# A change to a kernel

A Trainium2 kernel in raw Bass. Each change is traced through the code before it is run; then its result is given, and at the end why.

## The inputs

From the reference program:

~~~python
D_MODEL = 1024
BATCH = 1
SEQ = 512
DEPTH = 1
DEC_BATCH = 8
DEC_SEQ = 1
PAST_LEN = 4096
PAGE_SIZE = 128
A_GROUPS = 4
A_GROUP_W = 128
A_WIDTH = A_GROUPS * A_GROUP_W
CHUNK = 128
B_HEADS = 8
B_HEAD_DIM = 64
B_WIDTH = B_HEADS * B_HEAD_DIM
MOBA_BLOCK = 256
MOBA_TOPK = 3
Q_CHUNK = 8
MIX_WIDTH = A_WIDTH + B_WIDTH
IN_WIDTH = 3 * A_WIDTH + 4 * B_WIDTH
SPLIT_AT = (A_WIDTH, 2 * A_WIDTH, 3 * A_WIDTH, 3 * A_WIDTH + B_WIDTH,
            3 * A_WIDTH + 2 * B_WIDTH, 3 * A_WIDTH + 3 * B_WIDTH)
EPS = 1e-6
NEG = -1e30
kernel_name = "hymba_sgu_moba_alibi_step"
_drawn_inputs = setup_inputs
def setup_inputs(seed: int = 0) -> dict:
    key = jax.random.key(seed)
    ks = jax.random.split(key, 16)
    n_pages = PAST_LEN // PAGE_SIZE
    n_used = DEC_BATCH * n_pages
    n_phys = (n_used * 5 + 3) // 4
    perm = jax.random.permutation(ks[0], n_phys)
    page_table = perm[:n_used].reshape(DEC_BATCH, n_pages).astype(jnp.int32)
    nrm = jax.random.normal
    return {
        "x_prompt": nrm(ks[1], (BATCH, SEQ, D_MODEL), jnp.float32),
        "x_sample": nrm(ks[2], (DEC_BATCH, DEC_SEQ, D_MODEL), jnp.float32),
        "cache_k": nrm(ks[3], (DEPTH, n_phys, PAGE_SIZE, B_HEADS, B_HEAD_DIM), jnp.float32),
        "cache_v": nrm(ks[4], (DEPTH, n_phys, PAGE_SIZE, B_HEADS, B_HEAD_DIM), jnp.float32),
        "page_table": page_table,
        "g_pre": 1.0 + 0.05 * nrm(ks[5], (DEPTH, D_MODEL), jnp.float32),
        "w_in": nrm(ks[6], (DEPTH, D_MODEL, IN_WIDTH), jnp.float32) * D_MODEL ** -0.5,
        "sgu_gain": 1.0 + 0.05 * nrm(ks[7], (DEPTH, A_GROUPS, A_GROUP_W), jnp.float32),
        "sgu_w": nrm(ks[8], (DEPTH, A_GROUPS, CHUNK, CHUNK), jnp.float32) * CHUNK ** -0.5,
        "sgu_b": 1.0 + 0.1 * nrm(ks[9], (DEPTH, A_GROUPS, CHUNK), jnp.float32),
        "g_branch_a": 1.0 + 0.05 * nrm(ks[10], (DEPTH, A_WIDTH), jnp.float32),
        "g_branch_b": 1.0 + 0.05 * nrm(ks[11], (DEPTH, B_WIDTH), jnp.float32),
        "w_out": nrm(ks[12], (DEPTH, MIX_WIDTH, D_MODEL), jnp.float32) * MIX_WIDTH ** -0.5,
        "g_post": 1.0 + 0.05 * nrm(ks[13], (DEPTH, D_MODEL), jnp.float32),
    }
def setup_inputs(seed=0):
    import zlib
    import numpy as np
    out = dict(_drawn_inputs(seed))
    spreads = {}
    factors = {}
    for name, (base, spread) in spreads.items():
        noise = np.random.default_rng([zlib.crc32(name.encode()), seed]).standard_normal(out[name].shape)
        drawn = base * np.exp(spread * noise) if base else spread * noise
        out[name] = __import__('jax').numpy.asarray(drawn.astype(out[name].dtype))
    for name, factor in factors.items():
        out[name] = (out[name] * factor).astype(out[name].dtype)
    return out
~~~

## The kernel

This version passes the check below. Parts that the changes do not touch are left out, as marked.

~~~python
import concourse.bass as bass
import concourse.mybir as mybir
from contextlib import ExitStack
F32 = mybir.dt.float32
BF16 = mybir.dt.bfloat16
I32 = mybir.dt.int32
U32 = mybir.dt.uint32
ALU = mybir.AluOpType
ACT = mybir.ActivationFunctionType
AX = mybir.AxisListType
P = 128
D = 1024
KC = D // P
SEQ = 512
NT = SEQ // P
B = 8
H, HD = 8, 64
W = 512
G = 4
PAST = 4096
PAGE = 128
NPAGE = PAST // PAGE
BLK = 256
NB = PAST // BLK
TOP = 3
ROWS = PAGE // 2
EPS = 1e-6
SCALE = HD ** -0.5
NEG = -1e30
RING = 4096
SLOPES = [2.0 ** -(h + 1) for h in range(H)]
CHUNKS = ["q", "k", "v", "u", "va", "ga", "gb"]
COL = {"u": 0, "va": 1, "ga": 2, "q": 3, "k": 4, "v": 5, "gb": 6}
SP_HEADS = 6
def make_schedule():
    att = []
    pairs = [(h, i) for h in range(H) for i in range(NT)]
    for a in range(len(pairs) + 2):
        if a < len(pairs):
            att.append(("qk",) + pairs[a])
        if 1 <= a <= len(pairs):
            att.append(("ptr",) + pairs[a - 1])
        if a >= 2:
            att.append(("pv",) + pairs[a - 2])
    pre = [("wt",)] + [("xn", t) for t in range(NT)] + [("xs",)]
    out = []
    def chunk(c):
        steps = []
        name = CHUNKS[c]
        for t in range(NT):
            steps.append(("pj", c, t))
            if name == "k" and t >= 1:
                steps.append(("kt", t - 1))
            if name == "va" and t >= 1:
                steps.append(("sg", t - 1))
            if t == 0:
                steps.append(("spj", c))
            if t == 1:
                steps.append(("sfd", c))
            if t == 2 and name == "k":
                steps.append(("sn",))
        if name == "k":
            steps.append(("kt", NT - 1))
        if name == "va":
            steps.append(("sg", NT - 1))
        return steps
# ... lines 67 to 71 left out
        want = (i + 1) * len(att) // len(rest)
        prompt += att[n:want]
        n = want
    prompt += chunk(6)
    for t in range(NT):
        prompt += [("yt", t, 0), ("yt", t, 1)]
        if t >= 1:
            prompt += [("op", t - 1, 0), ("op", t - 1, 1)]
    prompt += [("op", NT - 1, 0), ("op", NT - 1, 1)]
    cost = {"pj": 7.2, "spj": 1.8, "sfd": 1.0, "kt": .3, "sg": .5, "qk": .6, "ptr": .2, "pv": .4,
            "op": 7.2, "yt": .3, "sn": 0.1}
    events = []
    T0, PERIOD = 8.0, PERIOD_US
    for b in range(B):
        t = T0 + PERIOD * b
        events.append((t, ("qb", b)))
        for n in range(NB):
            events.append((t + 17 + (PERIOD - 18) * (n + 1) / NB, ("km", b, n)))
        e = t + PERIOD
        events.append((e, ("dg", b)))
        for k, nm in enumerate(["gt", "bc"]):
            events.append((e + 2.5 + 3.0 * k, (nm, b)))
        events.append((e + 10, ("sr", b, 0)))
        for k, s in enumerate([("sr", b, 1), ("mt", b), ("mb", b), ("pvd", b)]):
            events.append((e + 15 + 3.0 * k, s))
    events = [(t if s[0] != "qb" or s[1] == 0 else t + 17, s) for t, s in events]
    events.sort(key=lambda x: x[0])
    now, res, k = 0.0, [], 0
    for s in prompt:
        while k < len(events) and events[k][0] <= now:
            res.append(events[k][1])
            k += 1
        res.append(s)
        now += cost[s[0]] + 0.0
    res += [s for _, s in events[k:]]
    first = res.index(("sfd", 0))
    early = [s for s in res[:first] if s[0] == "qb"]
    for s in early:
        res.remove(s)
    first = res.index(("sfd", 0))
    res[first + 1:first + 1] = early
    return pre + res + [("fin0",), ("fin1",), ("fin2",), ("fop", 0), ("ffd", 0), ("fop", 1), ("ffd", 1)]
PERIOD_US = 38.0
def hymba_kernel(nc, x_prompt, x_sample, cache_k, cache_v, page_table, g_pre, w_in, sgu_gain, sgu_w,
                 sgu_b, g_branch_a, g_branch_b, w_out, g_post,
                 y_prompt, y_sample, k_prompt, v_prompt, k_sample, v_sample, sgu_v_sample):
    SCHEDULE = make_schedule()
    pa_use, tp_use = {}, {}
    for s in SCHEDULE:
        if s[0] in ("pj", "sg", "qk", "op"):
            pa_use[s] = len(pa_use)
        if s[0] in ("kt", "ptr", "yt", "wt", "xs", "fin1"):
# ... lines 124 to 144 left out
    with ctx:
        def sb(name, shape, dt=F32):
            return ctx.enter_context(nc.sbuf_tensor(name, shape, dt))
        def pb(name):
            return ctx.enter_context(nc.psum_tensor(name, [P, 512], F32))
        def sem(name):
            return ctx.enter_context(nc.semaphore(name))
        K = sb("K", [P, NB, 2, W])
# ... lines 153 to 160 left out
        V = sb("V", [P, H * TOP, 2, HD])
        prod = sb("prod", [P, 4, TOP * 2 * HD])
        qb = sb("qb", [P, W])
# ... lines 164 to 166 left out
        ident = sb("ident", [P, P])
# ... lines 168 to 172 left out
        gpre = sb("gpre", [P, KC])
        gab = sb("gab", [P, KC])
# ... lines 175 to 208 left out
        selni = sb("selni", [1, H * TOP], I32)
# ... lines 210 to 217 left out
        MT = sb("MT", [H, B])
# ... lines 219 to 221 left out
        sn = sb("sn", [B, H])
# ... lines 223 to 226 left out
        PA = [pb("PA0"), pb("PA1")]
        TP = [pb("TP0"), pb("TP1")]
        PO = pb("PO")
        SM = pb("SM")
        KM = pb("KM")
        DC = pb("DC")
        s_xt = [sem(f"x_loaded{t}") for t in range(NT)]
        s_xs = sem("xs_loaded")
        s_w = [sem("w_loaded0"), sem("w_loaded1")]
        s_ws = sem("sgu_w_loaded")
        s_small = sem("small_loaded")
        s_gain = sem("gains_loaded")
        s_pt = sem("page_table_loaded")
        s_const = sem("constants_made")
        s_kidx = sem("k_index_made")
        s_k = [sem(f"k_block_loaded{n}") for n in range(NB)]
        s_km = sem("k_block_summed")
        s_v = sem("v_rows_loaded")
        s_store = sem("stored")
        s_dve = sem("dve_done")
        s_act = sem("act_done")
        s_pool = sem("pool_done")
        s_ms = sem("mean_square_ready")
# ... lines 250 to 253 left out
        tp_free = [sem("tp_free0"), sem("tp_free1")]
# ... lines 255 to 271 left out
        s_sel = sem("selection_ready")
        s_mul = sem("k_times_q_ready")
        s_red = sem("k_times_q_reduced")
# ... lines 275 to 294 left out
        WCH = len(CHUNKS) + 2
        krow_t = [yb[:, t, :] for t in range(NT)]
        def w_src(c):
            if c < len(CHUNKS):
                o = COL[CHUNKS[c]] * W
                return w_in_v[:, :, o:o + W]
            return w_out_v[:, :, (c - len(CHUNKS)) * W:(c - len(CHUNKS) + 1) * W]
        def wait_full(eng, full, n):
            eng.wait_ge(full[n % 2], n // 2 + 1)
        def wait_evac(eng, step):
            n = pa_use[step]
            eng.wait_ge(pa_free[n % 2], n // 2 + 1)
        def wait_tp_evac(eng, key):
            n = tp_use[key]
            eng.wait_ge(tp_free[n % 2], n // 2 + 1)
        def wait_free(eng, free, n):
            if n >= 2:
                eng.wait_ge(free[n % 2], n // 2)
        DCN = ["qb", "gt", "bc", "mt", "mb", "pvd"]
        dc_use, dc_order = {}, []
        for s in SCHEDULE:
            if s[0] in DCN or s[0] in ("sn", "fin0"):
                dc_use[s] = len(dc_use)
        def fetch_v(eng, b, heads, name):
            eng.wait_ge(s_sel, b + 1)
            if b > 0:
                eng.wait_ge(dc_full, dc_use[("pvd", b - 1)] + 1)
            for h in heads:
                regs = [eng.alloc_register(f"{name}{b}_{h}_{i}") for i in range(TOP * 2)]
                eng.load(regs, selpi[0:1, h * TOP * 2:(h + 1) * TOP * 2])
                for i in range(TOP * 2):
                    page = eng.snap(regs[i], min_val=0, max_val=n_phys - 1)
                    half = (i % 2) * ROWS
                    eng.dma_start(V[half:half + ROWS, h * TOP + i // 2, :, :],
                                  v_pages[bass.ds(page, 1), :, :, h * HD:(h + 1) * HD]
                                  .rearrange("a p r d -> p (a r) d")).then_inc(s_v, 16)
                for r in regs:
                    eng.free_register(r)
        @block.sync
        def _(sp):
            for t in range(NT):
                sp.dma_start(x_tile[t], x_rows[t].rearrange("p (a b) -> p a b", a=2)).then_inc(s_xt[t], 16)
            sp.dma_start(ws_rows, sgu_w.rearrange("l g t s -> t (l g) s")).then_inc(s_ws, 16)
            sp.dma_start(xs_sb, xs_rows).then_inc(s_xs, 16)
            sp.dma_start(wbuf[:, 0, :, :], w_src(0)).then_inc(s_w[0], 16)
            sp.dma_start(wbuf[:, 1, :, :], w_src(1)).then_inc(s_w[1], 16)
            for s in SCHEDULE:
                if (s[0] == "pj" and s[2] == NT - 1 and s[1] + 2 < WCH):
                    c = s[1] + 2
                    wait_full(sp, pa_full, pa_use[s])
                    sp.dma_start(wbuf[:, c % 2, :, :], w_src(c)).then_inc(s_w[c % 2], 16)
                if s[0] == "pj" and CHUNKS[s[1]] == "k":
                    t = s[2]
                    wait_evac(sp, s)
                    sp.dma_start(kp_rows[t], krow_t[t]).then_inc(s_krow_stored, 16)
                if s[0] == "pj" and CHUNKS[s[1]] == "v":
                    t = s[2]
                    wait_evac(sp, s)
                    sp.dma_start(vp_rows[t], v[:, t, :]).then_inc(s_vrow_stored, 16)
                if s[0] == "sfd" and CHUNKS[s[1]] in ("k", "v"):
                    sp.wait_ge(sm_free, 2 * s[1] + 2)
                    if CHUNKS[s[1]] == "k":
                        sp.dma_start(ks_rows, ks[:, :]).then_inc(s_krow_stored, 16)
                    else:
                        sp.dma_start(vs_rows, vs[:, :]).then_inc(s_vrow_stored, 16)
                if s[0] == "sfd" and CHUNKS[s[1]] == "va":
                    sp.wait_ge(s_vns, 1)
                    sp.dma_start(sv_rows, vns[:, :]).then_inc(s_vns_stored, 16)
                if s[0] == "bc":
                    fetch_v(sp, s[1], range(SP_HEADS), "vs")
                if s == ("pv", H - 1, NT - 1):
                    sp.wait_ge(s_ptused, H * NT)
                    for t in range(NT):
                        sp.dma_start(xres[t], x_rows[t].rearrange("p (a b) -> p a b", a=2)).then_inc(s_xres, 16)
                    sp.dma_start(gpost, g_post.broadcast_to([P, D])).then_inc(s_xres, 16)
                if s[0] == "op" and s[2] == 1:
                    t = s[1]
                    sp.wait_ge(s_yo, t + 1)
                    sp.dma_start(y_rows[t], xres[t].rearrange("p a b -> p (a b)")).then_inc(s_store, 16)
                if s == ("pvd", B - 1):
                    sp.wait_ge(dc_free, dc_use[s] + 1)
                    for j in range(4):
                        sp.dma_start(obs[:, :].rearrange("b (t j d) -> b t j d", t=2, j=4)[:, :, j, :],
                                     osb[32 * j:32 * j + 1, :, :].rearrange("a b (t d) -> a b t d", t=2)
                                     ).then_inc(s_obs, 16)
                    sp.dma_start(den[:, :], denr[:, :, :]).then_inc(s_obs, 16)
                    sp.dma_start(xs2_sb, xs_rows.rearrange("b (a c) -> b a c", a=4)).then_inc(s_obs, 16)
            sp.wait_ge(s_sout, 1)
            sp.dma_start(ys_rows.rearrange("b (a c) -> b a c", a=4), xs2_sb).then_inc(s_store, 16)
            sp.wait_ge(s_krow_stored, 16 * (NT + 1))
            sp.wait_ge(s_vns_stored, 16)
            sp.wait_ge(s_vrow_stored, 16 * (NT + 1))
            sp.wait_ge(s_store, 16 * (NT + 1))
        @block.gpsimd
        def _(pool):
            n_pool = [0]
            def link(ins):
                n_pool[0] += 1
                ins.then_inc(s_pool, 1)
                pool.wait_ge(s_pool, n_pool[0])
            pool.dma_start(ptb[:, :, :, :].rearrange("p b n j -> p (b n j)"),
                           page_table.rearrange("(a b) n -> a (b n)", a=1).broadcast_to([P, B * NPAGE])).then_inc(s_pt, 16)
            link(pool.iota(poff[:, :], [[0, 1]], base=0, channel_multiplier=1, allow_small_or_imprecise_dtypes=True))
            link(pool.tensor_scalar_add(poff[ROWS:P, :], poff[ROWS:P, :], -float(ROWS)))
# ... lines 399 to 404 left out
            def load_k(b, n):
                if b > 0:
                    pool.wait_ge(s_km, NB * (b - 1) + n + 1)
                pool.indirect_dma_start(K[:, n, :, :].rearrange("p r w -> p (r w)"), None, k_rows,
                                        bass.IndirectOffsetOnAxis(ap=kidx[:, b, n:n + 1], axis=0)
                                        ).then_inc(s_k[n], 16)
            for n in range(4):
                load_k(0, n)
            link(pool.memset(ident[:, :], 0.0))
            link(pool.affine_select(out=ident[:, :], in_=ident[:, :], compare_op=ALU.not_equal, fill=1.0,
                                    base=0, pattern=[[-1, P]], channel_multiplier=1))
            link(pool.memset(ones[:, :], 1.0))
            link(pool.memset(nhalf[:, :], -0.5))
            link(pool.memset(slid[:, :], 0.0))
            link(pool.memset(slid[:, 31:32], 1.0))
            link(pool.memset(hTs[:, :, :], 0.0))
            link(pool.memset(fold[:, :], 0.0))
            for j in range(4):
                link(pool.affine_select(out=fold[:, :], in_=fold[:, :], compare_op=ALU.not_equal, fill=1.0,
                                        base=-32 * j, pattern=[[-1, B]], channel_multiplier=1))
# ... lines 425 to 430 left out
            for h in range(H):
                link(pool.tensor_scalar(calibi[:, h, :], dist[:, :], SLOPES[h], None, ALU.mult))
                link(pool.memset(slope256[:, h:h + 1], SLOPES[h] * BLK))
            link(pool.iota(iota16[:, :], [[1, NB]], base=0, channel_multiplier=0,
                           allow_small_or_imprecise_dtypes=True))
            pool.wait_ge(s_ws, 16)
            for g in range(G):
                link(pool.affine_select(out=ws_rows[:, g, :], in_=ws_rows[:, g, :], compare_op=ALU.is_ge,
                                        fill=0.0, base=0, pattern=[[-1, P]], channel_multiplier=1))
            pool.wait_ge(s_small, 16 * 7)
            pool.memset(osb[:, :, :], 0.0).then_inc(s_const, 1)
            for n in range(4, NB):
                load_k(0, n)
            n_ms = [0]
            def make_rstd(rows, col, n=1):
                n_ms[0] += 1
                pool.wait_ge(s_ms, n_ms[0])
                at = slice(col, col + n)
                link(pool.tensor_scalar_add(rstd[0:rows, at], msum[0:rows, at], EPS))
                pool.tensor_tensor(rstd[0:rows, at], rstd[0:rows, at], nhalf[0:rows, 0:n], ALU.pow).then_inc(s_rs, 1)
            for s in SCHEDULE:
                if s[0] == "xn":
                    make_rstd(P, s[1])
                if s[0] == "xs":
                    make_rstd(B, 4)
                if s[0] == "pj" and CHUNKS[s[1]] == "va":
                    make_rstd(P, 8 + 4 * s[2], 4)
                if s[0] == "pj" and CHUNKS[s[1]] == "ga":
                    make_rstd(P, 24 + s[2])
                if s[0] == "pj" and CHUNKS[s[1]] == "gb":
# ... lines 461 to 463 left out
                if s[0] == "sfd" and CHUNKS[s[1]] == "ga":
                    make_rstd(B, 36)
                if s[0] == "op" and s[2] == 1:
                    make_rstd(P, 41 + 2 * s[1])
                if s[0] == "fin2":
                    make_rstd(B, 37)
                if s == ("ffd", 1):
                    make_rstd(B, 39)
                if s[0] == "bc":
                    b = s[1]
                    pool.wait_ge(s_sel, b + 1)
                    for h in range(H):
                        regs = [pool.alloc_register(f"n{b}_{h}_{i}") for i in range(TOP)]
                        pool.load(regs, selni[0:1, h * TOP:(h + 1) * TOP])
                        if 2 * b + h // 4 >= 1 and h % 4 == 0:
                            pool.wait_ge(s_red, 2 * b + h // 4)
                        for i in range(TOP):
                            n = pool.snap(regs[i], min_val=0, max_val=NB - 1)
                            last = pool.tensor_tensor(
                                prod[:, h % 4, i * 2 * HD:(i + 1) * 2 * HD].rearrange("p (r d) -> p r d", r=2),
                                K[:, bass.ds(n, 1), :, h * HD:(h + 1) * HD].rearrange("p a r d -> p (a r) d"),
                                qb[:, h * HD:(h + 1) * HD].unsqueeze(1).broadcast_to([P, 2, HD]), ALU.mult)
                        last.then_inc(s_mul, 1)
                        for r in regs:
                            pool.free_register(r)
                    if b + 1 < B:
                        pool.wait_ge(s_mul, H * (b + 1))
                        for n in range(NB):
                            load_k(b + 1, n)
        @block.tensor
        def _(pe):
            pe.wait_ge(s_const, 1)
            n_dc = [0]
            def dc_begin(s):
                if dc_use[s] >= 1:
                    pe.wait_ge(dc_free, dc_use[s])
            n_sm = [0]
            def sm_begin():
                if n_sm[0] >= 1:
                    pe.wait_ge(sm_free, n_sm[0])
                n_sm[0] += 1
            def sample_partials(w, src):
                for kc in range(KC):
                    j = kc % 4
                    last = pe.matmul(SM[32 * j:32 * j + 32, :], src[:, kc, :], w[:, kc, :],
                                     start=(kc < 4), stop=(kc >= 4), tile_position=(0, 32 * j))
                last.then_inc(sm_full, 1)
            for s in SCHEDULE:
                kind = s[0]
                if kind == "wt":
                    n = tp_use[s]
                    for g in range(G):
                        last = pe.transpose(TP[n % 2][:, g * P:(g + 1) * P], ws_rows[:, g, :], ident[:, :])
                    last.then_inc(tp_full[n % 2], 1)
                elif kind == "xn":
                    t = s[1]
                    pe.wait_ge(s_xn, t + 1)
                    for half in range(2):
                        n = tp_use[s + (half,)]
                        wait_free(pe, tp_free, n)
                        for i in range(4):
                            last = pe.transpose(TP[n % 2][:, i * P:(i + 1) * P],
                                                x_tile[t][:, half, i * P:(i + 1) * P], ident[:, :])
                        last.then_inc(tp_full[n % 2], 1)
                elif kind == "xs":
                    pe.wait_ge(s_xn, NT + 1)
                    n = tp_use[s]
                    wait_free(pe, tp_free, n)
                    for kc in range(KC):
                        last = pe.transpose(TP[n % 2][:, kc * B:(kc + 1) * B],
                                            xs_sb[:, kc * P:(kc + 1) * P], ident[0:B, 0:B])
                    last.then_inc(tp_full[n % 2], 1)
                elif kind == "pj":
                    c, t = s[1], s[2]
                    if t == 0:
                        pe.wait_ge(s_w[c % 2], 16 * (c // 2 + 1))
                        if c == 0:
                            for par in range(2):
                                last_n = max(tp_use[k] for k in tp_use if k[0] in ("xn", "xs") and tp_use[k] % 2 == par)
                                pe.wait_ge(tp_free[par], last_n // 2 + 1)
                    n = pa_use[s]
                    wait_free(pe, pa_free, n)
# ... lines 546 to 556 left out
                elif kind == "sfd":
                    sm_begin()
                    pe.matmul(SM[0:B, :], fold[:, :], spart[:, :], start=True, stop=True).then_inc(sm_full, 1)
                elif kind == "kt":
                    t = s[1]
                    wait_evac(pe, ("pj", 1, t))
                    n = tp_use[s]
                    wait_free(pe, tp_free, n)
                    for i in range(4):
                        last = pe.transpose(TP[n % 2][:, i * P:(i + 1) * P], krow_t[t][:, i * P:(i + 1) * P], ident[:, :])
# ... lines 567 to 576 left out
                elif kind == "qk":
                    h, i = s[1], s[2]
                    if (h, i) == (0, 0):
                        for t in (NT - 2, NT - 1):
                            n = tp_use[("kt", t)]
                            pe.wait_ge(tp_free[n % 2], n // 2 + 1)
                    n = pa_use[s]
                    wait_free(pe, pa_free, n)
# ... lines 585 to 588 left out
                elif kind == "ptr":
# ... lines 590 to 592 left out
                    n = tp_use[s]
                    wait_free(pe, tp_free, n)
                    for jt in range(i + 1):
                        last = pe.transpose(TP[n % 2][:, jt * P:(jt + 1) * P], pr[:, a % 2, jt * P:(jt + 1) * P], ident[:, :])
                    last.then_inc(tp_full[n % 2], 1)
                elif kind == "pv":
                    h, i = s[1], s[2]
                    a = h * NT + i
                    n = tp_use[("ptr", h, i)]
                    pe.wait_ge(tp_free[n % 2], n // 2 + 1)
                    if a == 0:
                        for t in (NT - 2, NT - 1):
                            wait_evac(pe, ("pj", 2, t))
                    if i == 0 and h >= 1:
                        pe.wait_ge(po_free, h)
# ... lines 608 to 611 left out
                elif kind == "yt":
# ... lines 613 to 615 left out
                    n = tp_use[s]
                    wait_free(pe, tp_free, n)
                    src = (ya if half == 0 else yb)
                    for i in range(4):
                        last = pe.transpose(TP[n % 2][:, i * P:(i + 1) * P], src[:, t, i * P:(i + 1) * P], ident[:, :])
                    last.then_inc(tp_full[n % 2], 1)
                elif kind == "op":
# ... lines 623 to 626 left out
                    if half == 0:
                        for hf in range(2):
                            n = tp_use[("yt", t, hf)]
                            pe.wait_ge(tp_free[n % 2], n // 2 + 1)
                    n = pa_use[s]
                    wait_free(pe, pa_free, n)
# ... lines 633 to 636 left out
                elif kind == "sn":
                    dc_begin(s)
                    pe.wait_ge(s_snr, 1)
                    pe.transpose(DC[0:H, 0:B], sn[:, :], ident[0:B, 0:B]).then_inc(dc_full, 1)
                elif kind == "qb":
                    b = s[1]
                    dc_begin(s)
                    pe.wait_ge(sm_free, 2)
                    pe.matmul(DC[:, :], ident[0:B, b:b + 1].broadcast_to([B, P]), qs[:, :],
                              start=True, stop=True).then_inc(dc_full, 1)
                elif kind == "km":
                    b, n = s[1], s[2]
# ... lines 649 to 657 left out
                elif kind == "gt":
                    dc_begin(s)
                    pe.wait_ge(s_gs, s[1] + 1)
                    pe.transpose(DC[0:H, 0:P], gsum[:, :], ident[:, :]).then_inc(dc_full, 1)
                elif kind == "bc":
                    dc_begin(s)
                    pe.wait_ge(s_spr, s[1] + 1)
                    pe.matmul(DC[:, 0:H * TOP * 3], ones[0:H, :], spread[:, :, :].rearrange("p a b -> p (a b)"),
                              start=True, stop=True).then_inc(dc_full, 1)
                elif kind == "mt":
                    dc_begin(s)
                    pe.wait_ge(s_mxr, s[1] + 1)
                    pe.transpose(DC[0:H, 0:P], mx[:, :], ident[:, :]).then_inc(dc_full, 1)
                elif kind == "mb":
                    dc_begin(s)
                    pe.wait_ge(s_dgm, s[1] + 1)
                    pe.matmul(DC[:, 0:H], ones[0:H, :], dgm[:, :], start=True, stop=True).then_inc(dc_full, 1)
                elif kind == "pvd":
                    b = s[1]
# ... lines 677 to 687 left out
                    pe.wait_ge(s_psm, b + 1)
                    pe.matmul(DC[0:1, 2 * HD:2 * HD + H], ones[:, 0:1], psm[:, :], start=True, stop=True).then_inc(dc_full, 1)
                elif kind == "fin0":
                    dc_begin(s)
                    pe.wait_ge(s_pnT, 1)
                    pe.transpose(DC[0:B, 0:H], pnT[:, :], ident[0:H, 0:H]).then_inc(dc_full, 1)
                elif kind == "fin2":
                    pe.wait_ge(s_fin, 1)
                    n = tp_use[s]
                    wait_free(pe, tp_free, n)
                    for kc in range(KC):
                        src = yas if kc < 4 else obs
                        last = pe.transpose(TP[n % 2][:, kc * B:(kc + 1) * B], src[:, (kc % 4) * P:(kc % 4 + 1) * P], ident[0:B, 0:B])
                    last.then_inc(tp_full[n % 2], 1)
                elif kind == "fop":
                    half = s[1]
                    if half == 0:
                        n = tp_use[("fin2",)]
                        pe.wait_ge(tp_free[n % 2], n // 2 + 1)
                    sm_begin()
                    sample_partials(wbuf[:, (len(CHUNKS) + half) % 2, :, :], hTs)
                elif kind == "ffd":
                    sm_begin()
                    pe.matmul(SM[0:B, :], fold[:, :], spart[:, :], start=True, stop=True).then_inc(sm_full, 1)
        @block.scalar
        def _(act):
            for dst, src in ((gpre[:, :], g_pre.rearrange("l (k p) -> p (l k)", p=P)),
                             (gab[:, 0:4], g_branch_a.rearrange("l (k p) -> p (l k)", p=P)),
                             (gab[:, 4:8], g_branch_b.rearrange("l (k p) -> p (l k)", p=P)),
                             (sgub[:, :], sgu_b.rearrange("l g t -> t (l g)")),
                             (w00[:, :], sgu_w[:, :, 0, 0].broadcast_to([B, G])),
                             (b00[:, :], sgu_b[:, :, 0].broadcast_to([B, G])),
                             (gain[:, :], sgu_gain.rearrange("l g c -> l (g c)").broadcast_to([P, W]))):
                act.dma_start(dst, src, allow_slow_non_contiguous=True).then_inc(s_small, 16)
            n_act = [0]
            def link(ins):
                n_act[0] += 1
                ins.then_inc(s_act, 1)
                act.wait_ge(s_act, n_act[0])
            squared = []
            def mean_square(src, rows, col, width, n, done, at=0):
                if squared and at == 0:
                    act.wait_ge(*squared[-1])
                squared.append((done, n))
                return act.activation(junk[0:rows, at:at + src.shape[-1]], src, ACT.Square,
                                      scale=float(width) ** -0.5, accum_out=msum[0:rows, col:col + 1])
            n_ms, n_sq = [0], [0]
            def mean_squares(src, rows, col, width):
                n_ms[0] += 1
                mean_square(src, rows, col, width, n_ms[0], s_ms).then_inc(s_ms, 1)
            def group_squares(src, rows, col):
                n_ms[0] += 1
                for g in range(G):
                    last = mean_square(src[:, g * P:(g + 1) * P], rows, col + g, P, n_ms[0], s_ms, at=g * P)
                last.then_inc(s_ms, 1)
            def half_square(src, rows, col):
                n_sq[0] += 1
                mean_square(src, rows, col, D, n_sq[0], s_sq).then_inc(s_sq, 1)
            for s in SCHEDULE:
                kind = s[0]
# ... lines 748 to 753 left out
                elif kind == "pj":
# ... lines 755 to 757 left out
                    if name == "va" and t >= 2:
                        wait_full(act, pa_full, pa_use[("sg", t - 2)])
                    if name == "ga" and t < 2:
                        wait_full(act, pa_full, pa_use[("sg", NT - 2 + t)])
                    if name in ("ga", "gb") and (name, t) not in (("ga", 0), ("ga", 1)):
                        act.wait_ge(s_ydone, (c - 5) * NT + t - 1)
                    wait_full(act, pa_full, n)
                    bank = PA[n % 2][:, :]
                    dst, fn, sc_ = {"q": (qT[:, t, :], ACT.Copy, SCALE), "k": (yb[:, t, :], ACT.Copy, 1.0),
# ... lines 767 to 769 left out
                                    "gb": (vn[:, t % 2, :], ACT.Silu, 1.0)}[name]
                    act.activation(dst, bank, fn, scale=sc_).then_inc(pa_free[n % 2], 1)
                    if name == "va":
                        act.wait_ge(pa_free[n % 2], n // 2 + 1)
                        group_squares(vn[:, t % 2, :], P, 8 + 4 * t)
                    if name == "ga":
                        wait_evac(act, ("sg", t))
                        mean_squares(ya[:, t, :], P, 24 + t, W)
                    if name == "gb":
                        act.wait_ge(po_free, H)
                        mean_squares(yb[:, t, :], P, 28 + t, W)
                elif kind == "sfd":
# ... lines 782 to 790 left out
                    dst, fn, sc_ = {"q": (qs, ACT.Copy, SCALE), "k": (ks, ACT.Copy, 1.0), "v": (vs, ACT.Copy, 1.0),
                                    "u": (yas, ACT.Gelu_apprx_tanh, 1.0), "va": (vns, ACT.Gelu_apprx_tanh, 1.0),
                                    "ga": (vns, ACT.Silu, 1.0), "gb": (ks, ACT.Silu, 1.0)}[name]
                    act.activation(dst[:, :], SM[0:B, :], fn, scale=sc_).then_inc(sm_free, 1)
                    if name == "va":
                        act.wait_ge(sm_free, 2 * c + 2)
# ... lines 797 to 805 left out
                elif kind == "ptr":
                    h, i = s[1], s[2]
                    a = h * NT + i
                    n = tp_use[s]
                    wait_full(act, tp_full, n)
                    if a >= 2:
                        act.wait_ge(s_ptused, a - 1)
                    act.copy(pT[:, a % 2, 0:i + 1, :], TP[n % 2][:, 0:(i + 1) * P].rearrange("p (j q) -> p j q", q=P)
                             ).then_inc(tp_free[n % 2], 1)
                elif kind == "bc":
                    fetch_v(act, s[1], range(SP_HEADS, H), "va")
                elif kind == "mb":
                    act.wait_ge(dc_free, dc_use[s] + 1)
                    act.activation(pex[:, :, :, :], sc[:, :, :, :], ACT.Exp).then_inc(s_pex, 1)
                elif kind == "op":
                    t, half = s[1], s[2]
                    n = pa_use[s]
                    wait_full(act, pa_full, n)
                    half_square(PA[n % 2][:, :], P, 40 + 2 * t + half)
                elif kind == "fin0":
# ... lines 826 to 831 left out
                elif kind == "ffd":
                    half = s[1]
                    act.wait_ge(sm_full, 2 * len(CHUNKS) + 2 * half + 2)
                    dst = (yas if half == 0 else obs)
                    act.copy(dst[:, :], SM[0:B, :]).then_inc(sm_free, 1)
                    act.wait_ge(sm_free, 2 * len(CHUNKS) + 2 * half + 2)
                    half_square(dst[:, :], B, 38 + half)
        @block.vector
        def _(dve):
            n_dve = [0]
            def link(ins):
                n_dve[0] += 1
                ins.then_inc(s_dve, 1)
                dve.wait_ge(s_dve, n_dve[0])
            n_rs = [0]
            def rstd_wait():
                n_rs[0] += 1
                dve.wait_ge(s_rs, n_rs[0])
            dve.wait_ge(s_const, 1)
            for s in SCHEDULE:
                kind = s[0]
                if kind == "wt":
                    n = tp_use[s]
                    wait_full(dve, tp_full, n)
                    dve.tensor_copy(wsT[:, :, :], TP[n % 2][:, :].rearrange("p (g t) -> p g t", g=G)
                                    ).then_inc(tp_free[n % 2], 1)
                elif kind == "xn":
                    t = s[1]
                    rstd_wait()
                    dve.tensor_scalar(x_tile[t], x_tile[t], rstd[:, t:t + 1], None, ALU.mult).then_inc(s_xn, 1)
                    for half in range(2):
                        n = tp_use[s + (half,)]
                        wait_full(dve, tp_full, n)
                        dve.tensor_tensor(hT[:, 4 * half:4 * half + 4, t * P:(t + 1) * P],
                                          TP[n % 2][:, :].rearrange("p (k q) -> p k q", k=4),
                                          gpre[:, 4 * half:4 * half + 4].unsqueeze(2).broadcast_to([P, 4, P]),
                                          ALU.mult).then_inc(tp_free[n % 2], 1)
                elif kind == "xs":
                    rstd_wait()
                    dve.tensor_scalar(xs_sb, xs_sb, rstd[0:B, 4:5], None, ALU.mult).then_inc(s_xn, 1)
                    n = tp_use[s]
                    wait_full(dve, tp_full, n)
                    dve.tensor_tensor(hTs[:, :, 0:B], TP[n % 2][:, 0:KC * B].rearrange("p (k b) -> p k b", k=KC),
                                      gpre[:, :].unsqueeze(2).broadcast_to([P, KC, B]),
                                      ALU.mult).then_inc(tp_free[n % 2], 1)
                elif kind == "pj":
                    c, t = s[1], s[2]
# ... lines 879 to 887 left out
                    if name in ("ga", "gb"):
                        rstd_wait()
                        y, col = (ya, 24 + t) if name == "ga" else (yb, 28 + t)
                        dve.scalar_tensor_tensor(out=y[:, t, :], in0=y[:, t, :], scalar=rstd[:, col:col + 1],
                                                 in1=vn[:, t % 2, :], op0=ALU.mult, op1=ALU.mult).then_inc(s_ydone, 1)
                elif kind in ("spj", "fop"):
                    c = s[1] if kind == "spj" else len(CHUNKS) + s[1]
                    dve.wait_ge(sm_full, 2 * c + 1)
                    dve.tensor_copy(spart[:, :], SM[:, :]).then_inc(sm_free, 1)
                elif kind == "sfd":
# ... lines 898 to 903 left out
                    if name == "va":
# ... lines 905 to 915 left out
                        link(last)
                        dve.tensor_tensor(yas[:, :], yas[:, :], obs[:, :], ALU.mult).then_inc(s_yas, 1)
                    if name == "ga":
                        rstd_wait()
                        link(dve.scalar_tensor_tensor(out=yas[:, :], in0=yas[:, :], scalar=rstd[0:B, 36:37],
                                                      in1=vns[:, :], op0=ALU.mult, op1=ALU.mult))
                elif kind == "kt":
# ... lines 923 to 925 left out
                    dve.tensor_copy(kT[:, :, t * P:(t + 1) * P], TP[n % 2][:, :].rearrange("p (f q) -> p f q", f=4)
                                    ).then_inc(tp_free[n % 2], 1)
                elif kind == "sg":
                    t = s[1]
# ... lines 930 to 936 left out
                elif kind == "qk":
# ... lines 938 to 940 left out
                    if a >= 2:
                        wait_full(dve, tp_full, tp_use[("ptr",) + divmod(a - 2, NT)])
                    wait_full(dve, pa_full, n)
                    m = (i + 1) * P
                    dve.scalar_tensor_tensor(out=pr[:, a % 2, 0:m], in0=alibi[:, SEQ - m:SEQ], scalar=SLOPES[h],
                                             in1=PA[n % 2][:, 0:m], op0=ALU.mult, op1=ALU.add).then_inc(pa_free[n % 2], 1)
                    dve.wait_ge(pa_free[n % 2], n // 2 + 1)
                    dve.tensor_reduce(smax[:, a % 2:a % 2 + 1], pr[:, a % 2, 0:m], AX.X, ALU.max,
                                      negate=True).then_inc(s_pmax, 1)
                elif kind == "pv" and s[2] == NT - 1:
                    h = s[1]
# ... lines 952 to 956 left out
                    dve.tensor_tensor(yb[:, :, h * HD:(h + 1) * HD], PO[:, 0:NT * HD].rearrange("p (t d) -> p t d", t=NT),
                                      rinv[:, :].unsqueeze(2).broadcast_to([P, NT, HD]), ALU.mult).then_inc(po_free, 1)
                elif kind == "yt":
                    t, half = s[1], s[2]
                    n = tp_use[s]
                    wait_full(dve, tp_full, n)
                    dve.tensor_tensor(hT[:, 4 * half:4 * half + 4, t * P:(t + 1) * P],
                                      TP[n % 2][:, :].rearrange("p (k q) -> p k q", k=4),
                                      gab[:, 4 * half:4 * half + 4].unsqueeze(2).broadcast_to([P, 4, P]),
                                      ALU.mult).then_inc(tp_free[n % 2], 1)
                elif kind == "op":
                    t, half = s[1], s[2]
# ... lines 969 to 973 left out
                    dve.tensor_tensor(stage[:, half, :], PA[n % 2][:, :], gpost[:, half * W:(half + 1) * W],
                                      ALU.mult).then_inc(pa_free[n % 2], 1)
                    if half == 1:
                        dve.tensor_tensor(msum[:, 41 + 2 * t:42 + 2 * t], msum[:, 40 + 2 * t:41 + 2 * t],
# ... lines 978 to 980 left out
                        dve.scalar_tensor_tensor(out=xres[t], in0=stage, scalar=rstd[:, 41 + 2 * t:42 + 2 * t],
                                                 in1=xres[t], op0=ALU.mult, op1=ALU.add).then_inc(s_yo, 1)
                elif kind == "sn":
                    dve.wait_ge(dc_full, dc_use[s] + 1)
                    dve.tensor_copy(snT[:, :], DC[0:H, 0:B]).then_inc(dc_free, 1)
                elif kind == "qb":
                    b = s[1]
                    if b >= 1:
                        dve.wait_ge(s_mul, H * b)
                    dve.wait_ge(dc_full, dc_use[s] + 1)
                    dve.tensor_copy(qb[:, :], DC[:, :]).then_inc(dc_free, 1)
# ... lines 992 to 1102 left out
_INS = ['x_prompt', 'x_sample', 'cache_k', 'cache_v', 'page_table', 'g_pre', 'w_in', 'sgu_gain', 'sgu_w',
        'sgu_b', 'g_branch_a', 'g_branch_b', 'w_out', 'g_post']
_OUTS = [(1, SEQ, D), (B, 1, D), (1, 1, SEQ, H, HD), (1, 1, SEQ, H, HD), (1, B, 1, H, HD), (1, B, 1, H, HD),
         (1, B, 1, W)]
def kernel(**inputs):
# ... lines 1108 to 1113 left out
    for name in _INS:
        a = _np.ascontiguousarray(inputs[name])
        arrays[f"in_{name}"] = a
        args.append(nc.dram_tensor(f"in_{name}", a.shape, _mybir.dt.from_np(a.dtype), kind="ExternalInput").ap())
    for i, shape in enumerate(_OUTS):
        args.append(nc.dram_tensor(f"out_{i}", shape, F32, kind="ExternalOutput").ap())
# ... lines 1120 to 1123 left out
~~~

## The check

Each version is built for the chip and then run in the instruction-level simulator with its race detector on. The run must end, and the outputs must be finite and agree with the reference within bounds. A version can fail by a data race, a semaphore race, a deadlock, NaN or inf, wrong values, a read of memory that it has not written, or a refusal by the build. The simulator fills memory that was never written with NaN and refuses most reads of bytes that still belong to an earlier tile.

## Change 1, to the kernel above

~~~diff
--- before.py
+++ after.py
@@ -42,7 +42,7 @@
             att.append(("ptr",) + pairs[a - 1])
         if a >= 2:
             att.append(("pv",) + pairs[a - 2])
-    pre = [("wt",)] + [("xn", t) for t in range(NT)] + [("xs",)]
+    pre = [("xn", t) for t in range(NT)] + [("wt",), ("xs",)]
     out = []
     def chunk(c):
         steps = []
@@ -78,31 +78,28 @@
         if t >= 1:
             prompt += [("op", t - 1, 0), ("op", t - 1, 1)]
     prompt += [("op", NT - 1, 0), ("op", NT - 1, 1)]
-    cost = {"pj": 7.2, "spj": 1.8, "sfd": 1.0, "kt": .3, "sg": .5, "qk": .6, "ptr": .2, "pv": .4,
-            "op": 7.2, "yt": .3, "sn": 0.1}
+    cost = {"pj": 7.0, "spj": 2.2, "sfd": 0.9, "kt": .3, "sg": .5, "qk": .5, "ptr": .2, "pv": .4, "sn": 0.1,
+            "op": 7.0, "yt": .3, "qb": .9, "km": .45, "dg": 0, "gt": .1, "bc": .1, "sr": 0, "mt": .1, "mb": .1,
+            "pvd": 3.0, "fv": 0}
     events = []
-    T0, PERIOD = 8.0, PERIOD_US
     for b in range(B):
-        t = T0 + PERIOD * b
-        events.append((t, ("qb", b)))
+        t = START_US + PERIOD_US * b
         for n in range(NB):
-            events.append((t + 17 + (PERIOD - 18) * (n + 1) / NB, ("km", b, n)))
-        e = t + PERIOD
-        events.append((e, ("dg", b)))
-        for k, nm in enumerate(["gt", "bc"]):
-            events.append((e + 2.5 + 3.0 * k, (nm, b)))
-        events.append((e + 10, ("sr", b, 0)))
-        for k, s in enumerate([("sr", b, 1), ("mt", b), ("mb", b), ("pvd", b)]):
-            events.append((e + 15 + 3.0 * k, s))
-    events = [(t if s[0] != "qb" or s[1] == 0 else t + 17, s) for t, s in events]
+            events.append((t + KM0 + (PERIOD_US - KM0) * (n + 1) / NB, ("km", b, n)))
+        e = t + PERIOD_US
+        chain = [(0, ("dg", b)), (2.0, ("gt", b)), (5.0, ("bc", b)), (7, ("fv", b, 0)), (10, ("sr", b, 0)),
+                 (14, ("fv", b, 1)), (15, ("sr", b, 1)), (18, ("mt", b)), (21, ("mb", b)), (PVD, ("pvd", b))]
+        events += [(e + dt, s) for dt, s in chain]
+        events.append((START_US if b == 0 else t + 16.5, ("qb", b)))
     events.sort(key=lambda x: x[0])
     now, res, k = 0.0, [], 0
     for s in prompt:
         while k < len(events) and events[k][0] <= now:
             res.append(events[k][1])
+            now += cost[events[k][1][0]]
             k += 1
         res.append(s)
-        now += cost[s[0]] + 0.0
+        now += cost[s[0]]
     res += [s for _, s in events[k:]]
     first = res.index(("sfd", 0))
     early = [s for s in res[:first] if s[0] == "qb"]
@@ -111,7 +108,8 @@
     first = res.index(("sfd", 0))
     res[first + 1:first + 1] = early
     return pre + res + [("fin0",), ("fin1",), ("fin2",), ("fop", 0), ("ffd", 0), ("fop", 1), ("ffd", 1)]
-PERIOD_US = 38.0
+START_US, PERIOD_US = 8.0, 44.0
+KM0, PVD = 20.0, 34.0
 def hymba_kernel(nc, x_prompt, x_sample, cache_k, cache_v, page_table, g_pre, w_in, sgu_gain, sgu_w,
                  sgu_b, g_branch_a, g_branch_b, w_out, g_post,
                  y_prompt, y_sample, k_prompt, v_prompt, k_sample, v_sample, sgu_v_sample):
@@ -234,9 +232,11 @@
         s_xs = sem("xs_loaded")
         s_w = [sem("w_loaded0"), sem("w_loaded1")]
         s_ws = sem("sgu_w_loaded")
+        s_gpre = sem("g_pre_loaded")
         s_small = sem("small_loaded")
         s_gain = sem("gains_loaded")
         s_pt = sem("page_table_loaded")
+        s_ident = sem("identity_made")
         s_const = sem("constants_made")
         s_kidx = sem("k_index_made")
         s_k = [sem(f"k_block_loaded{n}") for n in range(NB)]
@@ -411,8 +411,8 @@
             for n in range(4):
                 load_k(0, n)
             link(pool.memset(ident[:, :], 0.0))
-            link(pool.affine_select(out=ident[:, :], in_=ident[:, :], compare_op=ALU.not_equal, fill=1.0,
-                                    base=0, pattern=[[-1, P]], channel_multiplier=1))
+            pool.affine_select(out=ident[:, :], in_=ident[:, :], compare_op=ALU.not_equal, fill=1.0,
+                               base=0, pattern=[[-1, P]], channel_multiplier=1).then_inc(s_ident, 1)
             link(pool.memset(ones[:, :], 1.0))
             link(pool.memset(nhalf[:, :], -0.5))
             link(pool.memset(slid[:, :], 0.0))
@@ -437,7 +437,7 @@
             for g in range(G):
                 link(pool.affine_select(out=ws_rows[:, g, :], in_=ws_rows[:, g, :], compare_op=ALU.is_ge,
                                         fill=0.0, base=0, pattern=[[-1, P]], channel_multiplier=1))
-            pool.wait_ge(s_small, 16 * 7)
+            pool.wait_ge(s_small, 16 * 6)
             pool.memset(osb[:, :, :], 0.0).then_inc(s_const, 1)
             for n in range(4, NB):
                 load_k(0, n)
@@ -448,6 +448,21 @@
                 at = slice(col, col + n)
                 link(pool.tensor_scalar_add(rstd[0:rows, at], msum[0:rows, at], EPS))
                 pool.tensor_tensor(rstd[0:rows, at], rstd[0:rows, at], nhalf[0:rows, 0:n], ALU.pow).then_inc(s_rs, 1)
+            def k_times_q(b, heads):
+                if b >= 1:
+                    pool.wait_ge(s_red, 2 * b + heads[0] // 4)
+                for h in heads:
+                    regs = [pool.alloc_register(f"n{b}_{h}_{i}") for i in range(TOP)]
+                    pool.load(regs, selni[0:1, h * TOP:(h + 1) * TOP])
+                    for i in range(TOP):
+                        n = pool.snap(regs[i], min_val=0, max_val=NB - 1)
+                        last = pool.tensor_tensor(
+                            prod[:, h % 4, i * 2 * HD:(i + 1) * 2 * HD].rearrange("p (r d) -> p r d", r=2),
+                            K[:, bass.ds(n, 1), :, h * HD:(h + 1) * HD].rearrange("p a r d -> p (a r) d"),
+                            qb[:, h * HD:(h + 1) * HD].unsqueeze(1).broadcast_to([P, 2, HD]), ALU.mult)
+                    last.then_inc(s_mul, 1)
+                    for r in regs:
+                        pool.free_register(r)
             for s in SCHEDULE:
                 if s[0] == "xn":
                     make_rstd(P, s[1])
@@ -470,29 +485,19 @@
                 if s == ("ffd", 1):
                     make_rstd(B, 39)
                 if s[0] == "bc":
+                    pool.wait_ge(s_sel, s[1] + 1)
+                    k_times_q(s[1], range(4))
+                if s[0] == "sr" and s[2] == 0:
                     b = s[1]
-                    pool.wait_ge(s_sel, b + 1)
-                    for h in range(H):
-                        regs = [pool.alloc_register(f"n{b}_{h}_{i}") for i in range(TOP)]
-                        pool.load(regs, selni[0:1, h * TOP:(h + 1) * TOP])
-                        if 2 * b + h // 4 >= 1 and h % 4 == 0:
-                            pool.wait_ge(s_red, 2 * b + h // 4)
-                        for i in range(TOP):
-                            n = pool.snap(regs[i], min_val=0, max_val=NB - 1)
-                            last = pool.tensor_tensor(
-                                prod[:, h % 4, i * 2 * HD:(i + 1) * 2 * HD].rearrange("p (r d) -> p r d", r=2),
-                                K[:, bass.ds(n, 1), :, h * HD:(h + 1) * HD].rearrange("p a r d -> p (a r) d"),
-                                qb[:, h * HD:(h + 1) * HD].unsqueeze(1).broadcast_to([P, 2, HD]), ALU.mult)
-                        last.then_inc(s_mul, 1)
-                        for r in regs:
-                            pool.free_register(r)
+                    pool.wait_ge(s_red, 2 * b + 1)
+                    k_times_q(b, range(4, H))
                     if b + 1 < B:
                         pool.wait_ge(s_mul, H * (b + 1))
                         for n in range(NB):
                             load_k(b + 1, n)
         @block.tensor
         def _(pe):
-            pe.wait_ge(s_const, 1)
+            pe.wait_ge(s_ident, 1)
             n_dc = [0]
             def dc_begin(s):
                 if dc_use[s] >= 1:
@@ -512,6 +517,8 @@
                 kind = s[0]
                 if kind == "wt":
                     n = tp_use[s]
+                    pe.wait_ge(s_const, 1)
+                    wait_free(pe, tp_free, n)
                     for g in range(G):
                         last = pe.transpose(TP[n % 2][:, g * P:(g + 1) * P], ws_rows[:, g, :], ident[:, :])
                     last.then_inc(tp_full[n % 2], 1)
@@ -711,8 +718,9 @@
                     pe.matmul(SM[0:B, :], fold[:, :], spart[:, :], start=True, stop=True).then_inc(sm_full, 1)
         @block.scalar
         def _(act):
-            for dst, src in ((gpre[:, :], g_pre.rearrange("l (k p) -> p (l k)", p=P)),
-                             (gab[:, 0:4], g_branch_a.rearrange("l (k p) -> p (l k)", p=P)),
+            act.dma_start(gpre[:, :], g_pre.rearrange("l (k p) -> p (l k)", p=P),
+                          allow_slow_non_contiguous=True).then_inc(s_gpre, 16)
+            for dst, src in ((gab[:, 0:4], g_branch_a.rearrange("l (k p) -> p (l k)", p=P)),
                              (gab[:, 4:8], g_branch_b.rearrange("l (k p) -> p (l k)", p=P)),
                              (sgub[:, :], sgu_b.rearrange("l g t -> t (l g)")),
                              (w00[:, :], sgu_w[:, :, 0, 0].broadcast_to([B, G])),
@@ -812,8 +820,8 @@
                         act.wait_ge(s_ptused, a - 1)
                     act.copy(pT[:, a % 2, 0:i + 1, :], TP[n % 2][:, 0:(i + 1) * P].rearrange("p (j q) -> p j q", q=P)
                              ).then_inc(tp_free[n % 2], 1)
-                elif kind == "bc":
-                    fetch_v(act, s[1], range(SP_HEADS, H), "va")
+                elif kind == "fv":
+                    fetch_v(act, s[1], range(SP_HEADS + s[2], SP_HEADS + s[2] + 1), "va")
                 elif kind == "mb":
                     act.wait_ge(dc_free, dc_use[s] + 1)
                     act.activation(pex[:, :, :, :], sc[:, :, :, :], ACT.Exp).then_inc(s_pex, 1)
@@ -847,10 +855,10 @@
             def rstd_wait():
                 n_rs[0] += 1
                 dve.wait_ge(s_rs, n_rs[0])
-            dve.wait_ge(s_const, 1)
             for s in SCHEDULE:
                 kind = s[0]
                 if kind == "wt":
+                    dve.wait_ge(s_const, 1)
                     n = tp_use[s]
                     wait_full(dve, tp_full, n)
                     dve.tensor_copy(wsT[:, :, :], TP[n % 2][:, :].rearrange("p (g t) -> p g t", g=G)
@@ -862,6 +870,8 @@
                     for half in range(2):
                         n = tp_use[s + (half,)]
                         wait_full(dve, tp_full, n)
+                        if t == 0 and half == 0:
+                            dve.wait_ge(s_gpre, 16)
                         dve.tensor_tensor(hT[:, 4 * half:4 * half + 4, t * P:(t + 1) * P],
                                           TP[n % 2][:, :].rearrange("p (k q) -> p k q", k=4),
                                           gpre[:, 4 * half:4 * half + 4].unsqueeze(2).broadcast_to([P, 4, P]),
~~~

### Trace

1. The hunks, in order.
 - `pre`: `("wt",)` moves after the four `xn`; this renumbers TP slots.
 - `cost` and events: period 44, `KM0` 20, `PVD` 34, new steps `("fv", b, 0)` and `("fv", b, 1)`, and event cost added to `now`.
 - New semaphores `s_gpre` and `s_ident`.
 - Pool: the `ident` select increments `s_ident` instead of being linked; the `s_small` wait drops from 112 to 96.
 - Pool: `k_times_q`, four heads at `bc` and four at `sr 0`, touching `prod`, `selni`, `K`, `qb`, `s_red`, `s_mul`.
 - PE: its first wait is `s_ident`; `wt` waits for `s_const` and a free TP bank.
 - ACT: `gpre` load on `s_gpre`; V rows for heads 6 and 7 fetched at two `fv` steps.
 - DVE: the `s_const` wait moves into `wt`; an `s_gpre` wait comes before the first `hT` write.

2. TP numbering. The eight `xn` halves take 0..7, `wt` 8, `xs` 9. `wt` on PE: `wait_free(pe, tp_free, n)` with n=8 waits `tp_free[0] >= 4`; DVE frees 0, 2, 4, 6, which makes 4. `xs` waits `tp_free[1] >= 4`, met by 1, 3, 5, 7. DVE walks the same order, and its `wait_full` for n=8 needs `tp_full[0] >= 5`, the fifth use of that bank. The lines that fill `tp_use` are partly left out; the printed use `tp_use[s + (half,)]` fits a count in schedule order.

3. Does the first projection still see all of `hT`? At `c == 0` PE takes the maximum over `xn` and `xs` keys per parity. Even gives 6, so `tp_free[0] >= 4`; odd gives 9, so `tp_free[1] >= 5`. These cover every `hT` and `hTs` multiply.

4. `wsT` loses something there: with `wt` at 0, the old even wait (n=8, value 5) also lay past it. Now value 4 does not include the `wt` copy. Can `sg` read `wsT` early? The next TP use is `("kt", 0)`, n=10, and its `wait_free` demands `tp_free[0] >= 5`, which is exactly the increment of the `wt` copy. `kt` belongs to chunk 1 and `sg` to chunk 4, on the same PE stream, so the `wsT` write is waited for.

5. `ident`. The memset is linked, so the select reads finished data; the select then increments `s_ident`, and PE waits for 1 before any transpose. `link` counts only its own calls, so `n_pool` and `s_pool` stay equal. Any DVE read of `ident` in unprinted lines would come after a `tp_full` wait whose PE producer follows the `s_ident` wait.

6. The other constants. `fold`, `ones`, `slid` and the masked `ws_rows` are read by PE at `wt` or later, behind `pe.wait_ge(s_const, 1)`. `hTs` is cleared by Pool and written by DVE at `xs`, which follows the moved `s_const` wait. `nhalf` is Pool's own and linked.

7. DVE before `s_const`: `xn` touches `x_tile`, `rstd`, TP, `hT` and `gpre`. `rstd` is behind `s_rs`. `x_tile` is behind the chain ACT square, `s_ms`, Pool, `s_rs`. `gpre` formerly came through `s_small` and `s_const`; now `dve.wait_ge(s_gpre, 16)` precedes the first read, and 16 is the full increment that the Trainium skill's DMA page requires. Later reads, `xs` included, follow on the same engine.

8. Small loads: the list now holds `gab` twice, `sgub`, `w00`, `b00` and `gain`, so 6 × 16 = 96. The wait matches and is reachable. No other `s_small` wait is printed.

9. Pool's split. At b=0, `bc` runs heads 0..3 with no `s_red` wait; there is no earlier batch whose products in `prod` are still to be reduced. `sr 0` waits `s_red >= 1`, then heads 4..7 overwrite the four `prod` slots. At b=3, `bc` waits 6 and `sr 0` waits 7; at b=7, 14 and 15. These are the former values `2 * b + h // 4`. `s_mul` still rises by 8 per batch, and `load_k(b + 1, n)` still waits `H * (b + 1)`. `selni` is read for heads 4..7 later than before: can DVE rewrite it first? DVE's `qb` step for b+1 waits `s_mul >= H * (b + 1)`, and `qb(b+1)` comes before `bc(b+1)`.

10. Does the split deadlock? DVE's `sr 0` needs the first four products, issued at `bc`; Pool's second half then needs that reduction; `sr 1` needs the second half, issued one step earlier. The DVE `sr` body is left out. `qb(b+1)` at e+16.5 follows `sr 0` at e+10, so its `s_mul` wait points backward.

11. Event order after batch b ends at e: `dg` 0, `gt` 2, `bc` 5, `fv0` 7, `sr0` 10, `fv1` 14, `sr1` 15, `qb(b+1)` 16.5, `mt` 18, `mb` 21, first `km(b+1)` 21.5, `pvd` 34 (after block 8 at 33.5), block 15 at 44, then `dg(b+1)` at 44. That tie is exact, and the stable sort keeps `km` ahead, being appended earlier. `dc_use` is built from the same list that PE and DVE follow, so DC counts agree.

12. `sn` against the first batch: `sn` is reached near now = 64, while `mt(0)` is at 70, so `snT` exists in stream order before `mt`. All event and prompt kinds, `fv` included, have a `cost` entry. Only `qb(0)` is early enough to be moved behind `sfd 0`.

13. V rows. SP fetches 6 heads at `bc`; ACT fetches head 6 at `fv0` and head 7 at `fv1`, so 48 transfers per batch remain. Each call waits `s_sel >= b + 1` and the previous `pvd` on `dc_full`, so V is free. Is `selpi` rewritten before ACT's later load? `bc(b+1)` lies after `pvd(b)`, and `pvd` consumes the rows those loads fetch; its wait lines are left out. Both `fv` steps precede `pvd` in every batch, including the last.

14. Weighing: no printed line shows a fault. The riskiest accesses are the `sg` read of `wsT`, closed by the `kt` wait `tp_free[0] >= 5`, and the later Pool reads of `selni`, closed by `dve.wait_ge(s_mul, H * b)` at `qb`. Residual risk lies in left-out lines that might rely on the old event order. The forecast is a pass.

Verdict before the run: it passes the check (chance of passing: 83 in 100).

### Result

The version passed the check.

## Why change 1 passed

A near version deadlocked:

~~~text
DeadlockException: Deadlock detected!
simulate(): machine quiescent with 16 timeline(s) still parked — deadlock:
  Core 0: DVE waits for PL, PL waits for DVE.
  Core 0: DVE is stuck at I-9039 (TensorScalarPtr, kernel.py:888): rstd_ready (Sem138) is 6 and must be >= 7. PL I-4192 (TensorTensor, kernel.py:450) would add 1, but comes 61 instructions after I-9965, where PL is stuck; 18 more instructions would add to it.
  Core 0: PL is stuck at I-9965 (FusedRegOps, just before kernel.py:482): k_times_q_reduced (Sem169) is 6 and must be >= 7. DVE I-904
~~~

From that version to this one:

~~~diff
--- before.py
+++ after.py
@@ -449,4 +449,19 @@
                 link(pool.tensor_scalar_add(rstd[0:rows, at], msum[0:rows, at], EPS))
                 pool.tensor_tensor(rstd[0:rows, at], rstd[0:rows, at], nhalf[0:rows, 0:n], ALU.pow).then_inc(s_rs, 1)
+            def k_times_q(b, heads):
+                if b >= 1:
+                    pool.wait_ge(s_red, 2 * b + heads[0] // 4)
+                for h in heads:
+                    regs = [pool.alloc_register(f"n{b}_{h}_{i}") for i in range(TOP)]
+                    pool.load(regs, selni[0:1, h * TOP:(h + 1) * TOP])
+                    for i in range(TOP):
+                        n = pool.snap(regs[i], min_val=0, max_val=NB - 1)
+                        last = pool.tensor_tensor(
+                            prod[:, h % 4, i * 2 * HD:(i + 1) * 2 * HD].rearrange("p (r d) -> p r d", r=2),
+                            K[:, bass.ds(n, 1), :, h * HD:(h + 1) * HD].rearrange("p a r d -> p (a r) d"),
+                            qb[:, h * HD:(h + 1) * HD].unsqueeze(1).broadcast_to([P, 2, HD]), ALU.mult)
+                    last.then_inc(s_mul, 1)
+                    for r in regs:
+                        pool.free_register(r)
             for s in SCHEDULE:
                 if s[0] == "xn":
@@ -471,20 +486,10 @@
                     make_rstd(B, 39)
                 if s[0] == "bc":
+                    pool.wait_ge(s_sel, s[1] + 1)
+                    k_times_q(s[1], range(4))
+                if s[0] == "sr" and s[2] == 0:
                     b = s[1]
-                    pool.wait_ge(s_sel, b + 1)
-                    for h in range(H):
-                        regs = [pool.alloc_register(f"n{b}_{h}_{i}") for i in range(TOP)]
-                        pool.load(regs, selni[0:1, h * TOP:(h + 1) * TOP])
-                        if 2 * b + h // 4 >= 1 and h % 4 == 0:
-                            pool.wait_ge(s_red, 2 * b + h // 4)
-                        for i in range(TOP):
-                            n = pool.snap(regs[i], min_val=0, max_val=NB - 1)
-                            last = pool.tensor_tensor(
-                                prod[:, h % 4, i * 2 * HD:(i + 1) * 2 * HD].rearrange("p (r d) -> p r d", r=2),
-                                K[:, bass.ds(n, 1), :, h * HD:(h + 1) * HD].rearrange("p a r d -> p (a r) d"),
-                                qb[:, h * HD:(h + 1) * HD].unsqueeze(1).broadcast_to([P, 2, HD]), ALU.mult)
-                        last.then_inc(s_mul, 1)
-                        for r in regs:
-                            pool.free_register(r)
+                    pool.wait_ge(s_red, 2 * b + 1)
+                    k_times_q(b, range(4, H))
                     if b + 1 < B:
                         pool.wait_ge(s_mul, H * (b + 1))
~~~

The risky place is Pool's forward wait on `s_red`. Pool and DVE walk one `SCHEDULE`, so a wait inside a Pool step is safe if DVE reaches its increment without needing Pool work that comes after that wait.

The near version ran all eight heads at `bc`. At h = 4 it waited for `2 * b + h // 4`, and the message has `k_times_q_reduced` at 6 needing 7: b = 3, h = 4. That count comes from DVE's reduction, likely at `("sr", 3, 0)`, which `make_schedule` places after `bc`. DVE stood at a step between, needing `rstd_ready` 7; Pool's increment comes 61 instructions after its stuck point. Counting four `xn`, `xs` and the first `va` gives 6, so the seventh is likely `("pj", 4, 1)`.

Here `bc` calls `k_times_q(s[1], range(4))`, whose `s_red` wait, 2b, concerns the previous batch. `pool.wait_ge(s_red, 2 * b + 1)` now stands at `sr 0`, so Pool runs any `make_rstd` in the gap first. The starting kernel has the same loop at `bc`; its printed lines show no wait that protects it, only its schedule (38 us period, other costs), which likely put no rstd step in a gap. The rule comes from the code and the message.

On a chip. No chip run of this version is shown, and a pass in the simulator leaves that open.

The trace in hindsight. The forecast was right. Steps 9 and 10 carry it: Pool's second half moves to `sr 0`, and 6 and 7 at b = 3 are the right counts. Neither step names what the move prevents, a `make_rstd` step lying between `bc` and `sr 0` while Pool waits ahead.

At least one step is false. Step 10: "issued one step earlier"; by step 11's own times `("fv", b, 1)` at 14 lies between `sr 0` at 10 and `sr 1` at 15, so at least two steps.

Step 2 on `tp_use`, step 10 on the `sr` body and step 13 on the waits of `pvd` rested on left-out lines; the pass settles those doubts for the simulator.

To carry over. When engines walk one shared schedule and its times change, check every wait in a step for an increment made at a later step: any step between them at which the incrementing engine needs work of the waiting engine that comes after that wait closes a cycle.
